# A change to a kernel

A Trainium2 kernel in raw Bass. Each change is traced through the code before it is run; then its result is given, and at the end why.

## The inputs

From the reference program:

~~~python
D_MODEL = 2048
BATCH = 1
SEQ = 256
DEPTH = 1
DEC_BATCH = 8
DEC_SEQ = 4
PAST_LEN = 256
PAGE_SIZE = 128
HEAD_DIM = 128
N_HEADS = D_MODEL // HEAD_DIM
H_A = N_HEADS // 2
H_M = N_HEADS - H_A
W_A = H_A * HEAD_DIM
W_M = H_M * HEAD_DIM
MIX_WIDTH = W_A + W_M
QK_M = 2 * W_M
N_IN = 3 * W_A + H_A + QK_M + 2 * W_M + 2 * H_M
D_FF = 128 * ((8 * D_MODEL // 3 + 127) // 128)
CONV_W = 4
MLSTM_CHUNK = 64
Q_BLOCK = 128
EPS = 1e-6
ATTN_SCALE = HEAD_DIM ** -0.5
kernel_name = 'fox_mlstm_parallel_heads_macaron_step'
~~~

The reference program's inputs, by name, type and shape:

~~~text
x_prompt: float32 [1, 256, 2048]
x_sample: float32 [8, 4, 2048]
cache_k: float32 [1, 20, 128, 8, 128]
cache_v: float32 [1, 20, 128, 8, 128]
cache_logf: float32 [1, 20, 128, 8]
state_conv: float32 [1, 8, 3, 2048]
state_C: float32 [1, 8, 8, 128, 128]
state_n: float32 [1, 8, 8, 128]
state_m: float32 [1, 8, 8]
page_table: int32 [8, 2]
g_ffn1: float32 [1, 2048]
w1_gate: float32 [1, 2048, 5504]
w1_up: float32 [1, 2048, 5504]
w1_down: float32 [1, 5504, 2048]
g_mix: float32 [1, 2048]
w_in: float32 [1, 2048, 7192]
b_fox_f: float32 [1, 8]
b_m_i: float32 [1, 8]
b_m_f: float32 [1, 8]
conv_w: float32 [1, 4, 2048]
conv_b: float32 [1, 2048]
g_q: float32 [1, 128]
g_k: float32 [1, 128]
g_out_a: float32 [1, 8, 128]
g_out_m: float32 [1, 8, 128]
w_out: float32 [1, 2048, 2048]
g_ffn2: float32 [1, 2048]
w2_gate: float32 [1, 2048, 5504]
w2_up: float32 [1, 2048, 5504]
w2_down: float32 [1, 5504, 2048]
~~~

## The kernel

This version passes the check below. Parts that the changes do not touch are left out, as marked.

~~~python
from contextlib import ExitStack
import concourse.bass as bass
from concourse import mybir
from concourse.alu_op_type import AluOpType as ALU
F32 = mybir.dt.float32
F32R = mybir.dt.float32r
I32 = mybir.dt.int32
ACT = mybir.ActivationFunctionType
AX = mybir.AxisListType
P = 128
D = 2048
KD = D // P
# ... lines 13 to 56 left out
def build(nc, A, O):
# ... lines 58 to 75 left out
    ident, ones = t_("ident", [P, P]), t_("ones", [P, P])
# ... lines 77 to 107 left out
    ps = ctx.enter_context(nc.psum_tensor("ps", [P, NBANK, 512], F32))
# ... lines 109 to 198 left out
    small_loaded, pool_const = sem("small_loaded"), sem("pool_const")
# ... lines 200 to 218 left out
    wg, wu, wd = ([tiles_of(A[f"w{n}_{kind}"]) for n in (1, 2)] for kind in ("gate", "up", "down"))
    wi, wo = tiles_of(A["w_in"]), tiles_of(A["w_out"])
    @block.sync
    def _(sp):
# ... lines 223 to 336 left out
    def _(pool):
        nc.gpsimd.memset(ones[:, :], 1.0).then_inc(pool_const, 1)
        nc.gpsimd.memset(ident[:, :], 0.0).then_inc(pool_const, 1)
        pool.wait_ge(pool_const, 2)
        nc.gpsimd.affine_select(out=upper[:, :], in_=ones[:, :], compare_op=ALU.is_ge, fill=0.0, base=0,
                                pattern=[[1, P]], channel_multiplier=-1)
        nc.gpsimd.affine_select(out=lower[:, :], in_=ones[:, :], compare_op=ALU.is_ge, fill=0.0, base=0,
                                pattern=[[-1, P]], channel_multiplier=1)
        nc.gpsimd.affine_select(out=block4[:, :].rearrange("p (b t) -> p b t", t=TS),
                                in_=ones[0:SM, 0:SM].rearrange("p (b t) -> p b t", t=TS), compare_op=ALU.is_ge,
                                fill=0.0, base=0, pattern=[[-TS, NB], [0, TS]], channel_multiplier=1)
        nc.gpsimd.affine_select(out=ident[:, :], in_=ident[:, :], compare_op=ALU.not_equal, fill=1.0, base=0,
                                pattern=[[-1, P]], channel_multiplier=1).then_inc(pool_const, 1)
        pool.wait_ge(pool_const, 3)
        nc.gpsimd.affine_select(out=block4[:, :].rearrange("p (b t) -> p b t", t=TS),
                                in_=block4[:, :].rearrange("p (b t) -> p b t", t=TS), compare_op=ALU.is_ge,
                                fill=0.0, base=TS - 1, pattern=[[TS, NB], [0, TS]],
                                channel_multiplier=-1).then_inc(pool_const, 1)
        nc.gpsimd.affine_select(out=strip[:, :], in_=ones[:, 0:4], compare_op=ALU.is_ge, fill=0.0, base=0,
                                pattern=[[-SM, 4]], channel_multiplier=1).then_inc(pool_const, 1)
        pool.wait_ge(pool_const, 5)
        nc.gpsimd.affine_select(out=strip[:, :], in_=strip[:, :], compare_op=ALU.is_ge, fill=0.0, base=SM - 1,
                                pattern=[[SM, 4]], channel_multiplier=-1).then_inc(pool_const, 1)
# ... lines 360 to 415 left out
        pool.wait_ge(sem("n_rows_ready"), 2)
# ... lines 417 to 435 left out
    def _(act):
# ... lines 437 to 449 left out
        def split_groups(g, n, after, last=False):
# ... lines 451 to 553 left out
        def natural_copy(dst, bank, i, made, name):
            t, half, n = i // 2, i % 2, TT[i // 2][1]
            act.wait_ge(sem(made), i + 1)
            nc.scalar.copy(dst[0:n, t, half * 512:half * 512 + 512], ps[0:n, bank, :]).then_inc(sem(name), 1)
# ... lines 558 to 700 left out
    def _(dve):
# ... lines 702 to 725 left out
        def head_norm(j, x, gain):
            dve.wait_ge(sem("spread_done"), j + 1)
            bank = j % 2 + (6 if j < 2 * H else 1)
            return lambda out: nc.vector.scalar_tensor_tensor(out, x, gain, ps[:, bank, 0:T], ALU.mult, ALU.mult)
# ... lines 730 to 748 left out
        def first_group(i, g):
# ... lines 750 to 766 left out
            if i == 0:
# ... lines 768 to 770 left out
                dve.wait_ge(pool_const, 6)
# ... lines 772 to 858 left out
        dve.wait_ge(pool_const, 4)
# ... lines 860 to 1180 left out
        dve.wait_ge(sem("kmsT_done"), 2)
        dve.wait_ge(sem("qw_ready"), 1)
        for i in range(2):
            ins = nc.vector.tensor_tensor(
                qn[:, :, halves[i]].rearrange("p h (b t) -> p h b t", t=TS),
                qw[:, :, i, halves[i]].rearrange("p h (b t) -> p h b t", t=TS),
                n0T[:, 32 * i:32 * (i + 1)].rearrange("p (b h) -> p h b", h=H).unsqueeze(3).to_broadcast([P, H, 4, TS]),
                ALU.mult)
        ins.then_inc(sem("qn_ready"), 1)
        dve.wait_ge(sem("ws_exp"), 1)
        dve.wait_ge(sem("ws_scores"), 1)
        nc.vector.tensor_tensor(Ws[:, :, :], Ws[:, :, :], ps[0:SM, 7, 0:256].rearrange("p (h s) -> p h s", h=H),
                                ALU.mult).then_inc(sem("ws_ready"), 1)
        for h in range(H):
            dve.wait_ge(sem("dC_done"), h + 1)
            dve.wait_ge(sem("qC_done"), h + 1)
            for b in range(NB):
                x, c = C_ring[h % 4][:, b, :], TS * b + TS - 1
                ins = nc.vector.scalar_tensor_tensor(x, x, s_all[:, h, 0, c:c + 1],
                                                     ps[:, 3 + b % 4, b // 4 * HD:(b // 4 + 1) * HD], ALU.mult, ALU.add)
            ins.then_inc(sem("C_new"), 1)
            if h >= 2:
                dve.wait_ge(sem(f"Cp_stored{h % 2}"), 16 * (h // 2))
            nc.vector.tensor_copy(Cp[:, h % 2, :], ps[:, 3, 256:256 + HD]).then_inc(sem("Cp_ready"), 1)
            nc.vector.tensor_copy(n_new[:, 0, h:h + 1], ps[:, 3, 256 + HD:257 + HD])
            nc.vector.tensor_copy(kmn[:, 0, h * HD:(h + 1) * HD], ps[:, 4, 256:256 + HD]).then_inc(sem("state_out"), 1)
            if h + 1 < H:
                weights(h + 1)
        dve.wait_ge(sem("num_sample"), 1)
        nc.vector.tensor_copy(vm[:, :, TP:T], ps[:, 5, 0:256].rearrange("p (h s) -> p h s", h=H)).then_inc(sem("h_sample"), 1)
        dve.wait_ge(sem("sum_done"), SUM_Y + H)
        nc.vector.tensor_copy(counts[0:SM, :], ps[0:SM, 7, 0:TP])
        nc.vector.tensor_copy(counts[SM:2 * SM, P:TP], ps[SM:2 * SM, 7, P:TP])
        nc.vector.tensor_copy(counts[2 * SM:3 * SM, :], ps[2 * SM:3 * SM, 7, 0:TP]).then_inc(sem("counts_ready"), 1)
        dve.wait_ge(sem("nT_done"), 1)
        nc.vector.tensor_copy(n_rows[:, 0, :], ps[0:NB * H, 0, 0:HD]).then_inc(sem("n_rows_ready"), 1)
        nc.vector.tensor_copy(n_rows[0:H, 1, :], ps[0:H, 0, HD:2 * HD]).then_inc(sem("n_rows_ready"), 1)
        dve.wait_ge(sem("counts_summed"), 1)
        dve.wait_ge(sem("sum_done"), SUM_Y + H + 1)
        pieces = ((slice(0, TP), ps[0:H, 1, 0:TP], ps[0:H, 2, 0:TP]), (slice(TP, T), ps[0:H, 6, 0:SM], ps[0:H, 6, 64:64 + SM]))
        for c, den_h, sum_h in pieces:
            ins = nc.vector.scalar_tensor_tensor(ws_row[:, c], den_h, -1.0, em_row[:, c], ALU.mult, ALU.max)
        link(ins)
        for c, den_h, sum_h in pieces:
            ins = nc.vector.tensor_tensor(ws_row[:, c], den_h, ws_row[:, c], ALU.max)
        link(ins)
        link(nc.vector.reciprocal(ws_row[:, :], ws_row[:, :]))
        link(nc.vector.tensor_tensor(r_row[:, :], ws_row[:, :], ws_row[:, :], ALU.mult))
        dve.wait_ge(sem("sum_done"), SUM_Y + 2 * H + 1)
        for c, den_h, sum_h in pieces:
            nc.vector.tensor_tensor(xt[0:H, 1, c], sum_h, r_row[:, c], ALU.mult)
        link(nc.vector.tensor_copy(xt[0:H, 0, :], ps[0:H, 3, 0:T]))
        for b in range(4):
            dve.wait_ge(sem(f"C_stored{b}"), 16 * (H // 4))
        for b in range(2):
            dve.wait_ge(sem(f"Cp_stored{b}"), 16 * (H // 2))
        link(rsqrt_mean(3, root, rs[0:H, :, :], xt[0:H, :, :], xt[0:H, :, :], HD))
        link(nc.vector.tensor_tensor(root[:, 1, :], root[:, 1, :], ws_row[:, :], ALU.mult))
        parts(root, *root_parts).then_inc(sem("root_ready"), 1)
        for j in range(KD + 1):
            if j < KD:
                if j >= 2:
                    dve.wait_ge(sem("xn_ready"), 32 + j - 1)
                src = (ya if j < H else vm)[:, j % H, :]
                gain = vecs[:, (V_GA if j < H else V_GM) + j % H:(V_GA if j < H else V_GM) + j % H + 1]
                if j == H:
                    dve.wait_ge(sem("gated"), H + 1)
                ins = head_norm(2 * H + j, src, gain)(xt[:, j % 2, :])
                ins.then_inc(sem("xn_tmp"), 1)
            if j >= 1:
                operand_lo(j - 1, y_hi, y_lo)
        first_half(groups["out"], 1.0)
        last_half(2, groups["out"], 1.0, groups["gu1c"].width)
        dve.wait_ge(out_stored, 12 * 16)
        swiglu(1)
        for i in range(12):
            if i % 2 == 1:
                dve.wait_ge(sem("y_rows_done"), i + 1)
                t, n = TT[i // 4]
                nc.vector.tensor_copy(y_rows[0:n, t, (i % 4) * 512:(i % 4 + 1) * 512], ps[0:n, i % 4, :]).then_inc(sem("y_rows_ready_v"), 1)
# ... lines 1261 to 1266 stand in the diff
                pe.wait_ge(w_lo_ready, (turn0 + kt) * SLOTS + (2 * pair + 2))
                pe.wait_ge(x_ready[0], kt * SLOTS + (x_ready[1] + slots[-1] + 1))
                for b, c in enumerate(g.tiles):
                    if first and pair == 0:
                        pe.wait_ge(banks_free, gi * NBANK + (b + 1))
                    out = ps[:, b, 0:T]
                    for s in slots:
                        hi, lo, k = w_hi[:, s, c:c + P], w_lo[:, s, c:c + P], kt * SLOTS + s
                        mm(out, hi, x_hi[:, k, :], start=first and pair == 0 and s == slots[0], stop=False)
                        mm(out, hi, x_lo[:, k, :], start=False, stop=False)
                        ins = mm(out, lo, x_hi[:, k, :], start=False, stop=last and pair == 1 and s == slots[-1])
                    if b == len(g.tiles) - 1:
                        ins.then_inc(w_used, 1)
                    elif last and pair == 1:
                        ins.then_inc(bank_done, 1 if b < len(g.tiles) - 2 else NBANK + 1 - len(g.tiles))
                    if between:
                        between(2 * kt + pair, b)
        def group_products(g, i, x_hi, x_lo, x_ready):
            turn0, gi = i * g.turns + g.turn, i + g.index
            turn_products(g, turn0, gi, 0, x_hi, x_lo, True, False, x_ready)
            with pe.Fori(1, g.turns - 1) as kt:
                turn_products(g, turn0, gi, kt, x_hi, x_lo, False, False, x_ready)
            turn_products(g, turn0, gi, g.turns - 1, x_hi, x_lo, False, True, x_ready)
        def first_group(i, g, x_hi, x_lo, x_ready):
            turn_products(g, g.turn, g.index, 0, x_hi, x_lo, True, False, x_ready)
            with pe.Fori(1, g.turns - 1) as kt:
                turn_products(g, g.turn, g.index, kt, x_hi, x_lo, False, False, x_ready)
            if i == 0:
                pe.wait_ge(small_loaded, 16 * 16)
                tr(ps[:, 6, 0:P], vec_rows[:, 0, :], ident[:, :])
                tr(ps[:, 6, P:P + 18], vec_rows[0:18, 1, :], ident[0:18, 0:18])
                mm(ps[:, 6, 160:162], spread[:, :], block4[:, 0:2 * TS:TS], start=True, stop=True)
                mm(ps[:, 6, 192:224], spread[:, :], ident[0:SM, 0:SM], start=True, stop=True).then_inc(sem("vecT_done"), 1)
            pe.wait_ge(banks_free, NBANK + g.index * NBANK)
            pe.wait_ge(sem("x_added"), (KD - 1) * (i + 1))
            mm(ps[:, 7, 0:T], ones[:, :], x_acc, start=True, stop=True).then_inc(sem("x_summed"), 1)
            turn_products(g, g.turn, g.index, g.turns - 1, x_hi, x_lo, False, True, x_ready)
        def groups_products(g, count, x_hi, x_lo, x_ready):
            if count == 1:
                group_products(g, 0, x_hi, x_lo, x_ready)
            else:
                with pe.Fori(0, count) as i:
                    group_products(g, i, x_hi, x_lo, x_ready)
        def sums(i, bank, stop_start):
            pe.wait_ge(sem("sq_ready"), i + 1)
            mm(ps[:, bank, 0:T], ones[:, :], sq_ring[i % 4], start=stop_start[0],
               stop=stop_start[1]).then_inc(sem("sum_done"), 1)
        def spread_row(out, h, parts, start=True, stop=True):
            n = parts[0].shape[0]
            mm(out, sel[0:n, h, :], parts[0], start=start, stop=False)
            return mm(out, sel[0:n, h, :], parts[1], start=False, stop=stop)
        def head_sums(i0, bank, heads):
            for j in heads:
                pe.wait_ge(sem("sq_ready"), i0 + j + 1)
                mm(ps[0:H, bank + j // H, 0:T], one_hot[:, j % H, 0:H], sq_ring[(i0 + j) % 4], start=j % H == 0,
                   stop=j % H == H - 1).then_inc(sem("sum_done"), 1)
        def head_spread(bank, used, used0, n):
            pe.wait_ge(sem("root_ready"), n + 1)
            for j in range(2 * H):
                if j >= 2:
                    pe.wait_ge(sem(used), used0 + j - 1)
                spread_row(ps[:, bank + j % 2, 0:T], j % H, [x[:, j // H, :] for x in root_parts]).then_inc(
                    sem("spread_done"), 1)
        def swiglu(n):
            x, hid = mem[n]["x"], mem[n]["hid"]
            xr, hr = (sem("xn_ready"), 48 * n), sem("hid_ready")
            first_group(2 * n, groups[f"gu{n}c"], *x, xr)
            groups_products(groups[f"gu{n}a"], 5, *x, xr)
# ... lines 1335 to 1343 stand in the diff
                pe.wait_ge(sem("xT_copied"), t - 6)
            for r, n in TT:
                ins = tr(ps[:, 1 + t % 7, r * P:r * P + n], x_rows[0:n, r, t * P:(t + 1) * P], ident[0:n, 0:n])
                if t == 0 and r == 0:
                    ins.then_inc(w_used, 2)
            ins.then_inc(sem("xT_done"), 1)
        swiglu(0)
        g = groups["in_a"]
        xr = (sem("xn_ready"), 16)
        first_group(1, g, xm_hi, xm_lo, xr)
        lf = lambda t, kind, n=P: LF[0:n, t, kind * H:(kind + 1) * H]
        def gates():
            pe.wait_ge(sem("w_gates_split"), 1)
            for k in range(KD):
                out = ps[0:3 * H, 6, 0:T]
                mm(out, w_gates_hi[:, k, :], xm_hi[:, k, :], start=k == 0, stop=False)
                mm(out, w_gates_hi[:, k, :], xm_lo[:, k, :], start=False, stop=False)
                ins = mm(out, w_gates_lo[:, k, :], xm_hi[:, k, :], start=False, stop=k == KD - 1)
            ins.then_inc(sem("gates_done"), 1)
        def gates_to_columns():
            pe.wait_ge(sem("gates_row_ready"), 1)
            for t, n in TT:
                ins = tr(ps[0:n, 7, t * 3 * H:(t + 1) * 3 * H], gates_row[:, t * P:t * P + n], ident[0:3 * H, 0:3 * H])
            ins.then_inc(sem("gates_t_done"), 1)
        def k_spread(h):
            if h == 0:
                pe.wait_ge(sem("root_ready"), 1)
            if h >= 2:
                pe.wait_ge(sem("qk_normed"), h - 1)
            spread_row(ps[:, 6 + h % 2, 0:T], h, [x[:, 1, :] for x in root_parts]).then_inc(sem("spread_done"), 1)
        def q_spread(h):
            pe.wait_ge(sem("qk_normed"), H + h - 1)
            if 4 <= h < 6:
                pe.wait_ge(sem("kn_ready"), h + 1)
            spread_row(ps[:, 6 + h % 2, 0:T], h, [x[:, 0, :] for x in root_parts]).then_inc(sem("spread_done"), 1)
        def k_natural(i):
            (t, n), half = TT[i // 2], i % 2
            if i < 2:
                pe.wait_ge(sem("qk_normed"), H + 3 + i)
            else:
                pe.wait_ge(sem("kn_ready"), i - 1)
            for j in range(4):
                ins = tr(ps[0:n, 6 + i % 2, j * P:(j + 1) * P], ka[:, 4 * half + j, t * P:t * P + n], ident[:, :])
            ins.then_inc(sem("kT_done"), 1)
        def c_sums():
            pe.wait_ge(sem("qk_normed"), 2 * H - 1)
            mm(ps[0:H, 6, 0:P], lf(0, 0), neg_upper[:, :], start=True, stop=True)
            mm(ps[0:H, 6, P:TP], lf(0, 0), neg_ones[:, :], start=True, stop=False)
            mm(ps[0:H, 6, P:TP], lf(1, 0), neg_upper[:, :], start=False, stop=True).then_inc(sem("c_done"), 1)
        def beside_g1(step, b):
            if step == 1 and b == 5:
                gates()
            if step == 2 and b == 5:
                gates_to_columns()
            if step >= 5 and b == 5:
                head_sums(SUM_QK, 6, range(2 * step - 10, 2 * step - 8))
        def beside_g2(step, b):
            if step == 0 and b == 5:
                pe.wait_ge(sem("lf_ready"), 1)
            if 2 <= step <= 4 and b == 5:
                head_sums(SUM_QK, 6, range(2 * step + 2, 2 * step + 4))
        def beside_g3(step, b):
            if step == 0 and b == 5:
                head_sums(SUM_QK, 6, range(12, 2 * H))
            if step == 3:
                k_spread(b)
            if step == 4 and b < 2:
                k_spread(6 + b)
            if step == 4 and b >= 2:
                q_spread(b - 2)
            if step == 5:
                k_natural(b)
            if step == 6 and b < 4:
                q_spread(4 + b)
            if step == 6 and b == 4:
                c_sums()
        for i, beside in ((1, beside_g1), (2, beside_g2), (3, beside_g3)):
            for kt in range(g.turns):
                turn_products(g, g.turn + i * g.turns, g.index + i, kt, xm_hi, xm_lo, kt == 0, kt == g.turns - 1, xr, beside)
        pe.wait_ge(banks_free, NBANK + G_M * NBANK)
# ... lines 1424 to 1427 left out
                    pe.wait_ge(sem(read), i + 1)
                for j in range(4):
                    ins = tr(ps[0:n, bank0 + i, j * P:(j + 1) * P], src(4 * half + j, t * P, n), ident[:, :])
                ins.then_inc(sem(made), 1)
        pe.wait_ge(sem("neg_c_ready"), 1)
        natural(lambda h, c, n: ya[:, h, c:c + n], 2, "vT_done")
        pe.wait_ge(sem("vn_ready"), 6)
        def scores(h):
            if h >= 2:
                pe.wait_ge(sem("s_masked"), h - 1)
            for q, c0, c1 in ((0, 0, P), (1, P, 384)):
                out, n = ps[:, h % 2, c0:c1], c1 - c0
                mm(out, qa[:, h, q * P:(q + 1) * P], ka[:, h, 0:n], start=True, stop=False)
                ins = spread_row(out, h, [x[:, 0:n] for x in neg_c_parts], start=False)
            ins.then_inc(sem("s_done"), 1)
        def probs_t(h):
            pe.wait_ge(sem("p_ready"), h + 1)
            if h >= 2:
                pe.wait_ge(sem("pt_ready"), h - 1)
            for c in range(3):
                ins = tr(ps[:, 2 + h % 2, c * P:(c + 1) * P], Sm[:, h % 2, c * P:(c + 1) * P], ident[:, :])
            ins.then_inc(sem("pt_done"), 1)
        def values(h):
            pe.wait_ge(sem("pt_ready"), h + 1)
            if h >= 1:
                pe.wait_ge(sem("ya_ready"), h)
            mm(ps[:, 4, 0:TP], vn[:, 0, h * HD:(h + 1) * HD], PT[:, h % 2, 0:TP], start=True, stop=True)
            mm(ps[:, 4, P:TP], vn[:, 1, h * HD:(h + 1) * HD], PT[:, h % 2, TP:384], start=False, stop=True,
               skip_group_check=True).then_inc(sem("o_done"), 1)
        def keys_t(p):
            pe.wait_ge(sem(f"page_loaded{p % 3}"), 16 * (p // 3 + 1))
            if p >= 1:
                pe.wait_ge(sem("kpT_lo"), p)
                pe.wait_ge(sem("kpT_hi"), p)
            for half in range(2):
                for i in range(4):
                    c = (4 * half + i) * HD
                    ins = tr(ps[:, 5 + 2 * half, i * P:(i + 1) * P], page[:, p % 3, c:c + HD], ident[:, :])
                ins.then_inc(sem("kpT_done"), 1)
        def page_scores(p):
            b, c = p // NPG, p % NPG
            pe.wait_ge(sem("kpT_lo"), p + 1)
            pe.wait_ge(sem("kpT_hi"), p + 1)
            pe.wait_ge(sem("qz_ready"), b + 1)
            for h in range(H):
                r, col = h % 4 * SM, h // 4 * 256 + c * P
                ins = mm(ps[r:r + SM, 6, col:col + P], qz[:, b % 2, h * SM:(h + 1) * SM],
                         kpT[:, p % 2, h * HD:(h + 1) * HD], start=p == 0 and h < 4,
                         stop=True, skip_group_check=True)
            ins.then_inc(sem("sT_done"), 1)
        scores(0)
        for h in range(H):
            keys_t(2 * h)
            if h + 1 < H:
                scores(h + 1)
            page_scores(2 * h)
            probs_t(h)
            keys_t(2 * h + 1)
            if h >= 1:
                values(h - 1)
            page_scores(2 * h + 1)
        values(H - 1)
        for h in range(H):
            r = h % 4 * SM
            ins = mm(ps[r:r + SM, 5, h // 4 * SM:(h // 4 + 1) * SM], qa[:, h, TP:T], ka[:, h, TP:T], start=h < 4,
                     stop=True, skip_group_check=True)
        ins.then_inc(sem("sT_done"), 1)
        pe.wait_ge(sem("nl_ready"), 1)
        add = dict(start=False, stop=True, skip_group_check=True)
        for g2 in range(2):
            r = slice(g2 * P, (g2 + 1) * P)
            o0, o1 = ps[:, 6, g2 * 256:g2 * 256 + P], ps[:, 6, g2 * 256 + P:(g2 + 1) * 256]
            mm(o0, nl_past[:, 0, r], upper[:, :], **add)
            mm(o1, nl_past[:, 0, r], ones[:, :], **add)
            mm(o1, nl_past[:, 1, r], upper[:, :], **add)
        for g2 in range(2):
            r = slice(g2 * P, (g2 + 1) * P)
            o2 = ps[:, 5, g2 * SM:(g2 + 1) * SM]
            mm(o2, nl_past[:, 0, r], ones[:, 0:SM], **add)
            mm(o2, nl_past[:, 1, r], ones[:, 0:SM], **add)
# ... lines 1508 to 1513 stand in the diff
            tr(ps[:, 0, 256 + g2 * P:256 + (g2 + 1) * P], Ps[:, g2, P:2 * P], ident[:, :])
            ins = tr(ps[0:SM, 1, g2 * P:(g2 + 1) * P], Ps[:, g2, 2 * P:T], ident[:, :])
        ins.then_inc(sem("sample_pT"), 1)
        pe.wait_ge(sem("sample_pT_ready"), 2)
        for h in range(H):
            r = h % 4 * SM
            mm(ps[r:r + SM, 2, h // 4 * HD:(h // 4 + 1) * HD], PTn[:, h * SM:(h + 1) * SM],
               vn[0:SM, 2, h * HD:(h + 1) * HD], start=h < 4, stop=True, skip_group_check=True)
        for p in range(NB * NPG):
            pe.wait_ge(sem(f"v_loaded{p % VRING}"), 16 * (p // VRING + 1))
            pe.wait_ge(sem("pz_ready"), p + 1)
            for h in range(H):
                r = h % 4 * SM
                ins = mm(ps[r:r + SM, 2, h // 4 * HD:(h // 4 + 1) * HD], pz[:, p % 4, h * SM:(h + 1) * SM],
                         v_page[p % VRING][:, h * HD:(h + 1) * HD], **add)
            ins.then_inc(sem("sample_pv"), 1)
        pe.wait_ge(sem("out_rows_ready"), 1)
        for g2 in range(2):
            ins = tr(ps[:, 1, g2 * P:(g2 + 1) * P], out_rows[:, g2 * HD:(g2 + 1) * HD], ident[:, :])
        ins.then_inc(sem("sample_oT"), 1)
        gi_ = lambda t, n=P: G[0:n, t, 2 * H:3 * H]
        for bank, up, one, up4 in ((3, neg_upper, neg_ones, neg_upper4), (4, upper, ones, upper4)):
            for t in range(2):
                o = ps[0:H, bank, t * P:(t + 1) * P]
                if bank == 3:
                    mm(o, gi_(t), ident[:, :], start=True, stop=False)
                if t == 1:
                    mm(o, lf(0, 1), one[:, :], start=bank == 4, stop=False)
                mm(o, lf(t, 1), up[:, :], start=bank == 4 and t == 0, stop=True)
            o = ps[0:H, bank, TP:T]
            if bank == 3:
                mm(o, gi_(2, SM), ident[0:SM, 0:SM], start=True, stop=False)
            mm(o, lf(2, 1, SM), up4[:, :], start=bank == 4, stop=True).then_inc(sem("rows_done"), 1)
        pe.wait_ge(sem("state_loaded"), 3 * 16)
        tr(ps[:, 0, 0:NB * H], n_rows[:, 0, :], ident[0:NB * H, 0:NB * H]).then_inc(sem("edges_done"), 1)
# ... lines 1549 to 1554 stand in the diff
        pe.wait_ge(banks_free, NBANK + G_O * NBANK)
        pe.wait_ge(sem("s_rows_ready"), 1)
        for b in range(2):
            for j in range(4):
                ins = mm(ps[:, 6 + b, j * 96:(j + 1) * 96], sel[0:H, 4 * b + j, :].bitcast(F32), s_rows[:, :, :], start=True, stop=True)
            ins.then_inc(sem("s_all_done"), 1)
        natural(lambda h, c, n: vm[:, h, c:c + n], 0, "vT_done")
        pe.wait_ge(sem("rows_exp"), 3)
        pe.wait_ge(sem("s_all_ready"), 1)
        for a, row in enumerate((r_row, ws_row)):
            for t, n in TT:
                ins = tr(ps[0:n, 6, (3 * a + t) * H:(3 * a + t + 1) * H], row[:, t * P:t * P + n], ident[0:H, 0:H])
        ins.then_inc(sem("nat_done"), 1)
        def by_sequence(src, bank, made):
            for h in range(4):
                for j in range(4):
                    ins = mm(ps[j * SM:j * SM + 8, bank, h * HD:(h + 1) * HD], src(h)[:, j * 8:(j + 1) * 8], ident[:, :],
                             start=True, stop=True)
            ins.then_inc(sem(made), 1)
        pe.wait_ge(sem("s_all_ready"), 2)
        pe.wait_ge(sem("vws_ready"), 1)
        by_sequence(lambda h: vws[:, h, :], 7, "vsT_done")
        pe.wait_ge(sem("km_ready"), H)
        for i in range(4):
            pe.wait_ge(sem("vn_ready"), 6 + i + 1)
            for j in range(4):
                ins = tr(ps[:, i, j * P:(j + 1) * P], ext[:, H + 4 * (i % 2) + j, i // 2 * P:(i // 2 + 1) * P], ident[:, :])
            ins.then_inc(sem("kT_done"), 1)
        pe.wait_ge(sem("kws_ready"), 1)
        for i in range(2):
            pe.wait_ge(sem("vmn_sample"), i + 1)
            by_sequence(lambda h: kws[:, 4 * i + h, :], 4 + i, "kmsT_done")
        pe.wait_ge(sem("nat_ready"), 1)
        by_sequence(lambda h: vws[:, 4 + h, :], 6, "vsT_done")
        def scores(h):
            if h >= 1:
                pe.wait_ge(sem("w_ready"), h)
            else:
                pe.wait_ge(sem("kw_ready"), 2)
            k_, q_ = ext[:, H + h, :], ext[:, h, :]
            mm(ps[:, 0, 0:TP], k_[:, 0:P], q_[:, 0:TP], start=True, stop=True)
            mm(ps[:, 0, TP:384], k_[:, P:TP], q_[:, P:TP], start=True, stop=True)
            if h >= 1:
                pe.wait_ge(sem("e_exp"), 2 * h)
            spread_row(ps[:, 1, 0:TP], h, [x[:, 0:TP] for x in nR_parts], stop=False)
            mm(ps[:, 1, 0:P], ident_r[:, :], tri_r[:, :], start=False, stop=True)
            spread_row(ps[:, 1, TP:384], h, [x[:, P:TP] for x in nR_parts], stop=False)
            mm(ps[:, 1, TP:384], ident_r[:, :], tri_r[:, :], start=False, stop=True).then_inc(sem("sm_done"), 1)
        scores(0)
        for j in range(2 * H):
            if j == 0:
                pe.wait_ge(sem("kw_ready"), 4)
            if j == 2 * H - 8:
                pe.wait_ge(sem("kms_ready"), 2)
            ins = tr(ps[0:27, 2 + j // 4, (j % 4) * P:(j % 4 + 1) * P], conv_last[:, j, :], ident[:, :])
            if j % 4 == 3:
                ins.then_inc(sem("conv_rows_done"), 1)
        pe.wait_ge(sem("v_seq_ready"), 1)
        for h in range(H):
            ins = mm(ps[0:SM, 7, h * SM:(h + 1) * SM], ext[:, H + h, TP:T], ext[:, h, TP:T], start=True, stop=True)
        ins.then_inc(sem("ws_scores"), 1)
        pe.wait_ge(sem("conv_rows_ready"), 4)
        pe.wait_ge(sem("v_seq_ready"), 2)
        pe.wait_ge(sem("qw_ready"), 1)
        add = dict(start=False, skip_group_check=True)
        def head_sum(h):
            pe.wait_ge(sem("sq_ready"), SUM_Y + h + 1)
            mm(ps[2 * SM:3 * SM, 7, 0:TP], one_hot[:, h, :], sq_ring[(SUM_Y + h) % 4][:, 0:TP], start=h == 0, stop=True,
               skip_group_check=True).then_inc(sem("sum_done"), 1)
        for h in range(H):
            hd = slice(h * HD, (h + 1) * HD)
            if h >= 1:
                pe.wait_ge(sem("state_out"), h)
            mm(ps[:, 3, 256:257 + HD], kmn[:, 0, hd], vmn[:, 0, h, :], start=True, stop=False)
            mm(ps[:, 3, 256:257 + HD], kmn[:, 1, hd], vmn[:, 1, h, :], start=False, stop=True)
            for j in range(4):
                r = slice(j * SM, j * SM + 8)
                ins = mm(ps[:, 3 + j, 0:TP], kms[r, hd], v_seq[r, h, :, :], start=True, stop=True)
            ins.then_inc(sem("dC_done"), 1)
            pe.wait_ge(sem(f"C_loaded{h % 4}"), 16 * (h // 4 + 1))
            for b in range(NB):
                r = slice(b % 4 * SM, (b % 4 + 1) * SM)
                ins = mm(ps[r, 4, 256:256 + HD], qw[:, h, b // 4, :], C_ring[h % 4][:, b, :], start=b < 4, stop=True,
                         skip_group_check=True)
            ins.then_inc(sem("qC_done"), 1)
            if h + 1 < H:
                scores(h + 1)
            pe.wait_ge(sem("w_ready"), h + 1)
            if h >= 1:
                pe.wait_ge(sem("sq_ready"), SUM_Y + h)
            else:
                pe.wait_ge(sem("ws_ready"), 1)
            W = Wt[:, h % 2, :]
            mm(ps[:, 2, 0:TP], vmn[:, 0, h, 0:HD], W[:, 0:TP], start=True, stop=True)
            mm(ps[:, 2, P:TP], vmn[:, 1, h, 0:HD], W[:, TP:384], stop=True, **add).then_inc(sem("num_done"), 1)
            for c, cols, w in ((0, slice(0, TP), W[:, 0:TP]), (1, slice(P, TP), W[:, TP:384])):
                mm(ps[c * SM:(c + 1) * SM, 7, cols], one_hot[:, h, :], w, start=h == 0, stop=True, skip_group_check=True)
# ... lines 1652 to 1657 stand in the diff
        for h in range(H):
            ins = mm(ps[:, 5, h * SM:(h + 1) * SM], kmn[:, 0, h * HD:(h + 1) * HD], seq_rows[:, :], stop=True, **add)
        ins.then_inc(sem("num_sample"), 1)
        pe.wait_ge(sem("qn_ready"), 1)
        for h in range(H):
            mm(ps[0:SM, 6, 0:SM], one_hot[:, h, :], qn[:, h, :], start=h == 0, stop=True, skip_group_check=True)
        for h in range(H):
            mm(ps[0:SM, 6, 0:SM], one_hot[0:SM, h, :], Ws[:, h, :], stop=True, **add)
        pe.wait_ge(sem("counts_ready"), 1)
        mm(ps[0:H, 1, 0:TP], head_rows[0:2 * SM, :], counts[0:2 * SM, :], start=True, stop=True)
        mm(ps[0:H, 2, 0:TP], ident[2 * SM:3 * SM, 2 * SM:2 * SM + H], counts[2 * SM:3 * SM, :], start=True,
           stop=True).then_inc(sem("counts_summed"), 1)
        tr(ps[0:NB * H, 0, 0:HD], n_new[:, 1:1 + NB, :].rearrange("p b h -> p (b h)"), ident[:, :])
        tr(ps[0:H, 0, HD:2 * HD], n_new[:, 0, :], ident[:, :]).then_inc(sem("nT_done"), 1)
        pe.wait_ge(sem("sample_sq"), 1)
        for h in range(H):
            ins = mm(ps[0:SM, 6, 64:64 + SM], one_hot[:, h, :], sq_ring[0][:, h * SM:(h + 1) * SM], stop=True, **add)
        ins.then_inc(sem("sum_done"), 1)
        for j in range(H):
# ... lines 1677 to 1682 stand in the diff
        groups_products(groups["out"], 2, y_hi, y_lo, (sem("xn_ready"), 32))
        swiglu(1)
        pe.wait_ge(banks_free, NBANK + n_groups * NBANK)
        for i in range(12):
            t, n = TT[i // 4]
            if i >= 4:
                pe.wait_ge(sem("y_rows_ready" if i % 2 == 0 else "y_rows_ready_v"), (i - 4) // 2 + 1)
            for j in range(4):
                ins = tr(ps[0:n, i % 4, j * P:(j + 1) * P], X[:, (i % 4) * 4 + j, t * P:t * P + n], ident[:, :])
            ins.then_inc(sem("y_rows_done"), 1)
    ctx.close()
_OUTS = [("y_prompt", (1, TP, D)), ("y_sample", (NB, TS, D)), ("k_prompt", (1, 1, TP, H, HD)),
         ("v_prompt", (1, 1, TP, H, HD)), ("logf_prompt", (1, 1, TP, H)), ("conv_prompt", (1, 1, CW - 1, QK)),
         ("C_prompt", (1, 1, H, HD, HD)), ("n_prompt", (1, 1, H, HD)), ("m_prompt", (1, 1, H)),
         ("k_sample", (1, NB, TS, H, HD)), ("v_sample", (1, NB, TS, H, HD)), ("logf_sample", (1, NB, TS, H)),
         ("conv_sample", (1, NB, CW - 1, QK)), ("C_sample", (1, NB, H, HD, HD)), ("n_sample", (1, NB, H, HD)),
         ("m_sample", (1, NB, H))]
def kernel(**inputs):
    import numpy as _np
    import concourse.bacc as _bacc
    from concourse.bass_utils import run_bass_kernel_spmd as _run
    nc = _bacc.Bacc("TRN2", target_bir_lowering=False, num_devices=1)
    arrays, A, O = {}, {}, {}
    for name, value in inputs.items():
        a = _np.ascontiguousarray(value)
        arrays[f"in_{name}"] = a
        A[name] = nc.dram_tensor(f"in_{name}", a.shape, mybir.dt.from_np(a.dtype), kind="ExternalInput").ap()
    for name, shape in _OUTS:
        O[name] = nc.dram_tensor(f"out_{name}", shape, F32, kind="ExternalOutput").ap()
    build(nc, A, O)
    r = _run(nc, [arrays], core_ids=[0])
    return tuple(r.results[0][f"out_{name}"] for name, _ in _OUTS)
~~~

## The check

Each version is built for the chip and then run in the instruction-level simulator with its race detector on. The run must end, and the outputs must be finite and agree with the reference within bounds. A version can fail by a data race, a semaphore race, a deadlock, NaN or inf, wrong values, a read of memory that it has not written, or a refusal by the build. The simulator fills memory that was never written with NaN and refuses most reads of bytes that still belong to an earlier tile. The race detector takes semaphore waits and drains, with what follows from them, as order. Queue order serves between TensorE's matmuls and transposes, except in the row-tile case below; on another engine it does not order a compute instruction's write after an earlier compute instruction's read, whatever the distance. It also counts as data races, when nothing orders them, two engines on one PSUM bank and 32-partition quadrant, reads included; two matmuls from different row tiles of one tiling mode into one bank and quadrant; and two Pool instructions in which different Q7 cores both read or both write the same 16 partitions, the cores being counted from each operand's start partition. A wait on an engine's compute instruction covers its earlier compute instructions. Most reads of SBUF or PSUM bytes last written under another tensor's name are refused, padding included.

## Change 1, to the kernel above

~~~diff
--- before.py
+++ after.py
@@ -1261,6 +1261,9 @@
     @block.tensor
     def _(pe):
         mm, tr = nc.tensor.matmul, nc.tensor.transpose
+        def keep_busy(bank, n):
+            for _ in range(n):
+                mm(ps[:, bank, 0:P], ones[:, :], ones[:, :], start=True, stop=True)
         def turn_products(g, turn0, gi, kt, x_hi, x_lo, first, last, x_ready, between=None):
             for pair in range(2):
                 slots = [s for s in (2 * pair, 2 * pair + 1) if not (last and 0 < g.real % SLOTS <= s)]
@@ -1335,9 +1338,12 @@
             groups_products(groups[f"down{n}a"], 2, *hid, (hr, 43 * n))
             groups_products(groups[f"gu{n}b"], 5, *x, xr)
             groups_products(groups[f"down{n}b"], 2, *hid, (hr, 43 * n + CHUNK))
+        pe.wait_ge(pool_const, 1)
+        keep_busy(7, 7)
         pe.wait_ge(pool_const, 4)
         pe.wait_ge(sem("g1_loaded"), 16)
         tr(ps[:, 0, 0:KD], g1_rows[:, :], ident[0:KD, 0:KD]).then_inc(sem("g1T_done"), 1)
+        keep_busy(7, 18)
         for t in range(KD):
             pe.wait_ge(sem(f"x_loaded{t // 8}"), 48)
             if t >= 7:
@@ -1508,6 +1514,7 @@
             mm(o2, nl_new[:, r], upper4[:, :], **add)
             ins = mm(o2, spread[:, :], mask4_q[:, :], **add)
         ins.then_inc(sem("sample_logits"), 1)
+        keep_busy(3, 12)
         for g2 in range(2):
             pe.wait_ge(sem("sample_p"), g2 + 1)
             tr(ps[:, 0, g2 * P:(g2 + 1) * P], Ps[:, g2, 0:P], ident[:, :])
@@ -1549,6 +1556,7 @@
         for j in range(2 * H):
             ins = tr(ps[:, 5, j * 24:(j + 1) * 24], conv_rows[0:24, j * P:(j + 1) * P], ident[0:24, 0:24])
         ins.then_inc(sem("edges_done"), 1)
+        keep_busy(2, 12)
         pe.wait_ge(sem("ext_edges"), 2)
         pe.wait_ge(sem("ya_ready"), H + 1)
         groups_products(groups["in_m"], 4, xm_hi, xm_lo, (sem("xn_ready"), 16))
@@ -1652,6 +1660,7 @@
             if h >= 1:
                 head_sum(h - 1)
         head_sum(H - 1)
+        keep_busy(2, 4)
         pe.wait_ge(sem("state_out"), H)
         for h in range(H):
             mm(ps[:, 5, h * SM:(h + 1) * SM], vmn[0:SM, 2, h, 0:HD], Ws[:, h, :], start=h == 0, stop=True, skip_group_check=True)
@@ -1677,6 +1686,7 @@
             i = SUM_Y + H + 1 + j
             pe.wait_ge(sem("sq_ready"), i)
             mm(ps[0:H, 3, 0:T], one_hot[:, j, 0:H], sq_ring[i % 4], start=j == 0, stop=j == H - 1).then_inc(sem("sum_done"), 1)
+        keep_busy(4, 30)
         head_spread(1, "xn_tmp", 0, 1)
         pe.wait_ge(sem("xn_tmp"), KD)
         pe.wait_ge(sem("n_rows_ready"), 2)
~~~

### Trace

1. Hunks in order.
 - Hunk 1 defines `keep_busy(bank, n)`: n fp32 matmuls `ones` by `ones` into `ps[:, bank, 0:P]`, start and stop both True, no semaphore.
 - Hunk 2 adds `wait_ge(pool_const, 1)`, 7 matmuls into bank 7, then 18 more into bank 7 after the g1 transpose.
 - Hunk 3 adds 12 into bank 3 after `sample_logits`.
 - Hunk 4 adds 12 into bank 2 after `edges_done`.
 - Hunk 5 adds 4 into bank 2 after `head_sum(H - 1)`.
 - Hunk 6 adds 30 into bank 4 before `head_spread(1, ...)`.

2. Legality. `ones` is [P, P], both operands are in SBUF at partition 0, and the output is 128 fp32 columns, 512 bytes of a 2 KiB bank. The same tensor already serves as stationary operand and as moving operand (`mm(o1, nl_past[:, 0, r], ones[:, :], **add)`). `mm` and `P` are in scope, and no printed PE line rebinds `ones`.

3. Is `ones` written before the first read? Pool's first instruction is `memset(ones[:, :], 1.0).then_inc(pool_const, 1)`; the second, on `ident`, makes 2. Can the `ident` memset meet the new wait at 1 before `ones` has landed? An instruction's completion needs all eight cores, each core takes its shares in order, so the second completes after the first. The wait at 1 covers `ones` and nothing else, and `keep_busy` reads nothing else. The transpose using `ident` still stands behind `wait_ge(pool_const, 4)`. Closed.

4. Bank 7 at the start. `g1T_done` hands over bank 0, not bank 7. The x transposes use `1 + t % 7`: t=0 bank 1, t=6 bank 7, t=13 bank 7 after `xT_copied` reaches 7, t=15 bank 2. The 25 dummies precede t=6, so bank 7 has no earlier product to read. Its first value is announced by `xT_done` at t=6, a later PE instruction; matmuls finish in program order by the Trainium skill's TensorE page. Closed.

5. Bank 3 after `sample_logits`. Its last product is `probs_t(7)`, bank 2 + 7 % 2 = 3. Could its reader still be copying? `values(7)` waits `pt_ready` 8, and that precedes the dummies. The copy itself is left out, but `values` consumes PT from it. The logits announced just before are in banks 5 and 6. The next PE use is `rows_done`, starting with `mm(o, gi_(t), ident[:, :], start=True, ...)`; dummy data and written bits are cleared or overwritten there. For t=0, t=1 and the sample columns each opens with a start, so nothing accumulates onto 128.0. Closed.

6. Bank 2 after the edges. Earlier it accumulates the sample values: `start=h < 4`, then eight page steps with `**add`. A start=True dummy in the middle would destroy them, but the dummies come after all p steps and after `wait_ge(sem("out_rows_ready"), 1)`. The copying line is left out; `out_rows` is the product of that bank. Announced since then are banks 1 (`sample_oT`), 3 and 4 (`rows_done`), 0 and 5 (`edges_done`). None is bank 2. The `in_m` groups open each bank with `start=first and pair == 0`. Closed as far as printed.

7. Bank 2 after the head loop. For h=7 the numerator ends in `num_done` 8. Is it still being read? For h=1 the overwrite waits `sq_ready` SUM_Y+1; for h=4, SUM_Y+4. The matching value for h=7 is SUM_Y+8, and `head_sum(7)` waits exactly `SUM_Y + 7 + 1` before the dummies. So omitting a wait inside `keep_busy` costs nothing here. The denominators in bank 7 and the sample states in bank 5 are untouched. Next use is `mm(ps[0:H, 2, 0:TP], ..., start=True)`, and DVE reads it only after `counts_summed`. Closed.

8. Bank 4 before the spread. It held dC columns 0:256 and qC columns 256:384. DVE reads dC before `C_new`, then `kmn[:, 0, ...]` from `ps[:, 4, 256:256 + HD]` with `state_out`. PE waited `state_out` 8 already. DVE's running tail reads banks 7, 5, 0, then 1, 2, 6, then 3; none is 4. The head spread uses banks 1 and 2, matching `j % 2 + 1`. The output groups start bank 4 afresh. Closed for printed readers; ACT's lines are left out.

9. Row tiles and counts. The dummies use all 128 rows, and bank 2 already mixes K=32 with K=128 products in the passing code's queue. No semaphore count changes, and the single new wait has an unconditional producer, so no cycle arises. The 83 small matmuls are no run-time concern.

10. Weighing: every dummy lands in a drained bank and is replaced before any read. The riskiest is hunk 5's bank 2, closed by `pe.wait_ge(sem("sq_ready"), SUM_Y + h + 1)` in `head_sum(7)`. The residual doubt is an unseen reader of bank 2 or 4. The forecast is a pass.

Verdict before the run: it passes the check (chance of passing: 92 in 100).

### Result

The version passed the check. It also gave the right result on a Trainium2 chip.

## Why change 1 passed

A near version failed with a data race:

~~~text
PsumBankConflict: PSUM bank conflict (core 0): PE WRITE(ps) and the earlier DVE READ(ps) both use PSUM bank 0, partitions 0-31, and nothing orders them: the earlier instruction is DVE instruction #1221 and engine PE is only synchronized with DVE instructions through #1219.
Prior Instruction I-5860 : DVE TensorCopy out=[dt.float32@n_rows_set+128:[[256, 8], [1, 128]]] in=[dt.float32@ps_set+128:[[4096, 8], [1, 128]]]  update:S[n_rows_ready]++1
[cut]
~~~

From that version to this one:

~~~diff
--- before.py
+++ after.py
@@ -1687,5 +1687,5 @@
             pe.wait_ge(sem("sq_ready"), i)
             mm(ps[0:H, 3, 0:T], one_hot[:, j, 0:H], sq_ring[i % 4], start=j == 0, stop=j == H - 1).then_inc(sem("sum_done"), 1)
-        keep_busy(0, 30)
+        keep_busy(4, 30)
         head_spread(1, "xn_tmp", 0, 1)
         pe.wait_ge(sem("xn_tmp"), KD)
~~~

The placement most easily broken is `keep_busy(4, 30)`, which runs while DVE is in its tail. Earlier, PE passed `pe.wait_ge(sem("state_out"), H)`. DVE's last printed read of bank 4, the `kmn` copy from `ps[:, 4, 256:256 + HD]`, carries that increment, and the bank 4 reads feeding `C_new` come earlier on DVE. The 30 matmuls therefore overwrite a drained bank. The printed DVE tail after that reads banks 5, 7, 0, 1, 2, 6 and 3, and the output groups reopen bank 4 with a start.

The near version differs only in `keep_busy(0, 30)`. The message's reader writes `n_rows` at +128 on 8 partitions from `ps` at +128, which is `nc.vector.tensor_copy(n_rows[0:H, 1, :], ps[0:H, 0, HD:2 * HD])`. PE was ordered only through DVE #1219 and the read is #1221; #1219 is likely the `counts_ready` copy. The waits that cover the read, `root_ready` inside `head_spread` and `pe.wait_ge(sem("n_rows_ready"), 2)`, come after the dummies. The deciding rule, from the message and the PSUM page, is that two engines on one bank and quadrant need an order between them, whatever the columns.

The trace in hindsight. The forecast was right. Step 8 decided it: `state_out` 8 covers bank 4, and DVE's tail touches other banks, bank 0 included, which is where the near version raced. One detail there is false: "reads banks 7, 5, 0" has the order wrong. The `vm` copy from bank 5 comes before the `counts` copies from bank 7, so it is 5, 7, 0; the conclusion is unaffected. Step 6 also miscounts: its "eight page steps" are sixteen, since `for p in range(NB * NPG)` covers 8 sequences of 2 pages each; the dummies still stand after all of them. Step 10 called hunk 5's bank 2 the riskiest, while the near run shows that the bank choice of the 30 matmuls was the sharper one. Steps 5, 6 and 8 rested partly on left-out readers of banks 3, 2 and 4; the pass settles those for the checker. The sum of 83 matmuls recounts correctly.

To carry over. When filler matmuls are added to a PSUM bank, find the last read of that bank by each other engine and a PE wait covering it that stands before the filler. A wait a few lines later, or disjoint columns of the bank, does not protect the read.
